# A change to a kernel

A Trainium2 kernel in raw Bass. Each change is traced through the code before it is run; then its result is given, and at the end why.

## The inputs

From the reference program:

~~~python
D_MODEL = 1024
BATCH = 1
SEQ = 1024
DEPTH = 1
PLE_DIM = 256
EPS = 1e-6
N_HEADS = 8
QK_NOPE = 64
QK_ROPE = 32
QK_HEAD = QK_NOPE + QK_ROPE
V_HEAD = 64
Q_LORA = 256
KV_LORA = 128
ROPE_THETA = 10000.0
Q_BLOCK = 128
ATTN_WIDTH = N_HEADS * V_HEAD
POOL_WINDOWS = (2, 4, 8, 16)
POOL_GROUPS = 4
POOL_WIDTH = 512
POOL_GROUP_DIM = POOL_WIDTH // POOL_GROUPS
N_EXPERTS = 32
TOP_K = 4
D_EXPERT = 1024
SWIGLU_ALPHA = 1.702
SWIGLU_LIMIT = 7.0
EXPERT_BLOCK = 128
IN_SPLITS = (Q_LORA, Q_LORA + KV_LORA, Q_LORA + KV_LORA + QK_ROPE,
             Q_LORA + KV_LORA + QK_ROPE + POOL_WIDTH)
IN_PROJ_WIDTH = Q_LORA + KV_LORA + QK_ROPE + POOL_WIDTH + 2 * D_MODEL
kernel_name = "hybrid_mla_pool_moe_ple_block"
~~~

The reference program's inputs, by name, type and shape:

~~~text
x: float32 [1, 1024, 1024]
p: float32 [1, 1, 1024, 256]
positions: int32 [1, 1024]
g_mix: float32 [1, 1024]
w_in: float32 [1, 1024, 2976]
g_q_lat: float32 [1, 256]
w_q_b: float32 [1, 256, 768]
g_kv_lat: float32 [1, 128]
w_kv_b: float32 [1, 128, 1024]
g_q_head: float32 [1, 96]
g_k_nope: float32 [1, 64]
g_k_rope: float32 [1, 32]
w_pool: float32 [1, 4, 128, 128]
pool_scale: float32 [1, 512]
w_attn_out: float32 [1, 512, 1024]
w_pool_out: float32 [1, 512, 1024]
w_o: float32 [1, 1024, 1024]
g_ffn: float32 [1, 1024]
w_router: float32 [1, 1024, 32]
b_router: float32 [1, 32]
w_gate_up: float32 [1, 32, 1024, 2048]
b_gate_up: float32 [1, 32, 2048]
w_down: float32 [1, 32, 1024, 1024]
b_down: float32 [1, 32, 1024]
g_ple: float32 [1, 1024]
w_ple_gate: float32 [1, 1024, 1024]
w_ple: float32 [1, 256, 1024]
~~~

## The kernel

This version passes the check below. Parts that the changes do not touch are left out, as marked.

~~~python
from contextlib import ExitStack
import numpy as np
import concourse.bass as bass
from concourse import mybir
ALU = mybir.AluOpType
ACT = mybir.ActivationFunctionType
AX = mybir.AxisListType
F32 = mybir.dt.float32
BF16 = mybir.dt.bfloat16
I32 = mybir.dt.int32
U32 = mybir.dt.uint32
P = 128
# ... lines 13 to 16 left out
TOP_K = 4
POOL_WINDOWS = (2, 4, 8, 16)
NEG = -1e30
BANK = 512
# ... lines 21 to 24 left out
def ahead_loop(eng, tiles, ready, begin, finish):
    def tile(n, b):
        begin(n, b)
        ready(n + 1, 1 - b)
        finish(n, b)
    ready(0, 0)
    tile(0, 0)
    with eng.Fori(0, tiles // 2 - 1) as i:
        tile(2 * i + 1, 1)
        tile(2 * i + 2, 0)
    begin(tiles - 1, 1)
    finish(tiles - 1, 1)
def nothing(n, b):
    pass
def pair_loop(eng, tiles, body, first=0):
    with eng.Fori(first // 2, tiles // 2) as i:
        for b in (0, 1):
            body(2 * i + b, b)
def view(arena, start, *dims):
    flat = arena[:, start:start + int(np.prod(dims))]
    if len(dims) == 1:
        return flat
    names = "abc"[:len(dims)]
    return flat.rearrange(
        f"p ({' '.join(names)}) -> p {' '.join(names)}", **{n: d for n, d in zip(names, dims)})
def build(nc, x, p, positions, g_mix, w_in, g_q_lat, w_q_b, g_kv_lat, w_kv_b, g_q_head, g_k_nope,
          g_k_rope, w_pool, pool_scale, w_attn_out, w_pool_out, w_o, g_ffn, w_router, b_router,
          w_gate_up, b_gate_up, w_down, b_down, g_ple, w_ple_gate, w_ple, out):
    S, D = x.shape[1:]
    T = S // P
    K = D // P
# ... lines 56 to 60 left out
    V = w_kv_b.shape[2] // H - NOPE
# ... lines 62 to 66 left out
    E = w_router.shape[2]
    FF = w_down.shape[2]
    KF = FF // P
    PLE = p.shape[3]
    KP = PLE // P
# ... lines 72 to 76 left out
    x2d, out2d = x[0], out[0]
    w_in, w_q_b, w_kv_b, w_attn_out, w_pool_out, w_o = (
        a[0] for a in (w_in, w_q_b, w_kv_b, w_attn_out, w_pool_out, w_o))
    w_gate_up, w_down, w_ple_gate, w_ple, p2d = w_gate_up[0], w_down[0], w_ple_gate[0], w_ple[0], p[0, 0]
    x1_dram = nc.dram_tensor("x1_rows", [S, D], F32).ap()
# ... lines 82 to 85 left out
    with ExitStack() as top:
        def sb(name, shape, dt=F32, ctx=top):
            return ctx.enter_context(nc.sbuf_tensor(name, shape, dt))
        arena_w = sb("arena_w", [P, 3 * 8192])
        arena_h = sb("arena_h", [P, 8192])
        arena_m = sb("arena_m", [P, 8192])
        arena_a = sb("arena_a", [P, 8192])
        ident = sb("ident", [P, P])
        gain_row = sb("gain_row", [P, D])
# ... lines 95 to 97 left out
        dest_all = sb("dest_all", [P, T, TOP_K], I32)
        gates_all = sb("gates_all", [P, T, TOP_K])
# ... lines 100 to 102 left out
        banks = [top.enter_context(nc.psum_tensor(f"bank{i}", [P, BANK], F32)) for i in range(8)]
        always = top.enter_context(nc.semaphore("always"))
        def wait_value(eng, sem, value):
            if not isinstance(value, int):
                value = eng.to_reg(value)
                eng.wait_ge(always, 1)
            eng.wait_ge(sem, value)
# ... lines 110 to 128 left out
            def sem(n):
                if n not in sems:
                    sems[n] = ctx.enter_context(nc.semaphore(f"{name}_{n}"))
                return sems[n]
# ... lines 133 to 135 left out
        def front():
            ctx, sem = stage("front")
            PAD = POOL_WINDOWS[-1]
            with ctx:
# ... lines 140 to 189 left out
                with nc.Block() as block:
# ... lines 191 to 197 left out
                        sp.dma_start(xt[1], x2d[P:2 * P, :]).then_inc(sem("x1"), 16)
# ... lines 199 to 222 left out
                                           base=0, pattern=[[-1, P]], channel_multiplier=1).then_inc(sem("ident"), 1)
# ... lines 224 to 276 left out
                        def turn(n):
                            pe.wait_ge(sem("xn_ready"), n + 1)
                            if n >= 2:
                                pe.wait_ge(sem("latT"), n - 1)
                            if n >= 3:
                                pe.wait_ge(sem("mixed"), n - 2)
                            for k in range(K):
                                t = pe.transpose((TP0, TP1)[k // 4][:, (k % 4) * P:(k % 4 + 1) * P],
                                                 xt[n % 2][:, k * P:(k + 1) * P], ident[:, :])
                            t.then_inc(sem("xT_psum"), 1)
# ... lines 287 to 343 left out
                        pe.wait_ge(sem("ident"), 1)
# ... lines 345 to 399 left out
                        def scale(n):
                            b = n % 2
                            act.wait_ge(sem(f"x{b}"), 16 * (n // 2 + 1))
                            act.activation(junk_x, xt[b], ACT.Square, scale=float(D) ** -0.5, accum_out=ms[b]).then_inc(sem("a_ms"), 1)
                            act.wait_ge(sem("a_ms"), n + 1)
                            act.activation(rms[b], ms[b], ACT.Sqrt, bias=eps[:, :]).then_inc(sem("rms"), 1)
                        def turn(n):
                            act.wait_ge(sem("xT_psum"), n + 1)
                            act.activation(hT[:, 0:4, columns(n)], TP0[:, :].rearrange("p (k t) -> p k t", t=P), ACT.Copy).then_inc(sem("hT_act"), 1)
# ... lines 409 to 482 left out
                        def gate(n, j, order):
                            act.wait_ge(sem("gates_psum"), order)
                            act.activation(gate_first[n][j], GATES[n][j][:, :], ACT.Sigmoid)
# ... lines 486 to 492 left out
                    def _(dve):
# ... lines 494 to 528 left out
                        def scale(n):
                            b = n % 2
                            dve.wait_ge(sem("rms"), n + 1)
                            dve.reciprocal(rstd[b], rms[b]).then_inc(sem("v_rstd"), 1)
                            if n == 0:
                                dve.wait_ge(sem("gain"), 16)
                            dve.wait_ge(sem("v_rstd"), n + 1)
                            dve.scalar_tensor_tensor(xt[b], xt[b], rstd[b], gain_row[:, :], ALU.mult, ALU.mult).then_inc(sem("xn_ready"), 1)
                        def turn(n):
                            dve.wait_ge(sem("xT_psum"), n + 1)
                            dve.tensor_copy(hT[:, 4:8, columns(n)], TP1[:, :].rearrange("p (k t) -> p k t", t=P)).then_inc(sem("hT_dve"), 1)
# ... lines 540 to 574 left out
                        def windows(n):
# ... lines 576 to 590 left out
                            for g, window in enumerate(POOL_WINDOWS):
                                first = PAD + (window if n == 0 else 0)
# ... lines 593 to 625 left out
        def attend():
            ctx, sem = stage("att")
            with ctx:
# ... lines 629 to 638 left out
                SCALE = float(1.0 / np.sqrt(HD))
                score = [banks[0:2], banks[2:4]]
                turn = banks[4:6]
                obank = banks[6:8]
                AHEAD = 2
                with nc.Block() as block:
                    @block.sync
                    def _(sp):
# ... lines 647 to 649 left out
                    def _(pool):
# ... lines 651 to 679 left out
                    def _(pe):
# ... lines 681 to 688 left out
                        def scores(h, b, s):
# ... lines 690 to 694 left out
                            for j in range(0, width, BANK):
                                w = min(BANK, width - j)
                                last = j + w == width
                                m = pe.matmul(score[s % 2][j // BANK][:, 0:w], qTh[b][0:HD, s * P:(s + 1) * P], kTh[b][0:HD, j:j + w],
                                              start=True, stop=not last, skip_group_check=True)
                            m = pe.matmul(score[s % 2][s // 4][:, w - P:w], identb[:, :], maskb[:, :], start=False, stop=True,
                                          skip_group_check=True)
# ... lines 702 to 746 left out
                    def _(act):
# ... lines 748 to 751 left out
                        def exps(h, s):
# ... lines 753 to 755 left out
                            pair = score[s % 2]
                            if two:
                                act.activation(prob[s % 2][:, 0:BANK], pair[0][:, :], ACT.Exp, bias=negmax[s % 2], scale=SCALE,
                                               accum_out=total[s % 2])
                                act.activation(prob[s % 2][:, BANK:(s + 1) * P], pair[1][:, 0:(s - 3) * P], ACT.Exp, bias=negmax[s % 2],
                                               scale=SCALE, accum_out=total2[s % 2]).then_inc(sem("exps"), 1)
                            else:
                                act.activation(prob[s % 2][:, 0:n1], pair[0][:, 0:n1], ACT.Exp, bias=negmax[s % 2], scale=SCALE,
                                               accum_out=total[s % 2]).then_inc(sem("exps"), 1)
# ... lines 765 to 780 left out
                        def keep_out(h, b, pair, half):
                            wait_value(act, sem("o_psum"), 2 * h + (half + 1))
                            rows = attnT[b * V:(b + 1) * V, bass.ds(pair, 1), :].rearrange("p o s -> p (o s)")
# ... lines 784 to 796 left out
                    def _(dve):
# ... lines 798 to 800 left out
                        def maxes(h, s):
                            wait_value(dve, sem("scores"), T * h + (s + 1))
                            pair = score[s % 2]
# ... lines 804 to 838 left out
        def merge():
            ctx, sem = stage("merge")
            with ctx:
                WB = 8192
# ... lines 843 to 846 left out
                sig = [[view(arena_w, WB + 6144 + 512 * (2 * n + j), BANK) for j in (0, 1)] for n in (0, 1)]
                prod = [[view(arena_w, WB + 8192 + 512 * (2 * n + j), BANK) for j in (0, 1)] for n in (0, 1)]
                with nc.Block() as block:
                    @block.sync
                    def _(sp):
# ... lines 852 to 855 left out
                        def load(c, b):
                            s = sem(f"w{b}")
                            sp.dma_start(wga[b], w_in[:, columns(GATE_A, c)].rearrange("(k p) n -> p k n", p=P)).then_inc(s, 16)
                            sp.dma_start(wgp[b], w_in[:, columns(GATE_P, c)].rearrange("(k p) n -> p k n", p=P)).then_inc(s, 16)
                            sp.dma_start(wya[b], w_attn_out[:, columns(0, c)].rearrange("(k p) n -> p k n", p=P)).then_inc(s, 16)
                            sp.dma_start(wyp[b], w_pool_out[:, columns(0, c)].rearrange("(k p) n -> p k n", p=P)).then_inc(s, 16)
# ... lines 862 to 869 left out
                    def _(pe):
                        def column(c, b):
                            wait_value(pe, sem(f"w{b}"), 32 * c + 32 * b)
                            for n in (0, 1):
                                ga, gp, ya, yp = banks[4 * n:4 * n + 4]
                                half = slice(n * BANK, (n + 1) * BANK)
# ... lines 876 to 894 left out
                    def _(act):
# ... lines 896 to 900 left out
                                    act.activation(sig[n][j], banks[4 * n + j][:, :], ACT.Sigmoid).then_inc(sem("sig"), 1)
# ... lines 902 to 906 left out
                    def _(dve):
# ... lines 908 to 913 left out
                                wait_value(dve, sem("sig"), 4 * c + (2 * n - 2))
# ... lines 915 to 924 left out
                    def _(pool):
# ... lines 926 to 931 left out
        def route():
            ctx, sem = stage("route")
            with ctx:
                w_out = view(arena_w, 0, K, D)
                xt = [view(arena_a, D * b, D) for b in (0, 1)]
                x1 = [view(arena_a, D * (2 + b), D) for b in (0, 1)]
                h2 = [view(arena_a, D * (4 + b), D) for b in (0, 1)]
                junk = view(arena_a, D * 6, D)
# ... lines 940 to 945 left out
                part = view(arena_h, 5130, 1)
                ms, rms, rstd = (view(arena_h, 5132 + j, 1) for j in range(3))
# ... lines 948 to 956 left out
                dst = [view(arena_h, 5576 + 4 * b, TOP_K).bitcast(I32) for b in (0, 1)]
# ... lines 958 to 970 left out
                key, cls, oh, first, shift_e, nit = (view(arena_a, 7840 + E * j, E) for j in range(6))
# ... lines 972 to 980 left out
                TB0, TB1, LG, RK = banks[4:8]
                with nc.Block() as block:
                    @block.sync
                    def _(sp):
# ... lines 985 to 991 left out
                        def store(n, b):
                            wait_value(sp, sem("h2_ready"), n + 1)
                            sp.dma_start(x1_dram[bass.ds(n * P, P), :], x1[b]).then_inc(sem("stored"), 16)
                            sp.dma_start(h2_dram[bass.ds(n * P, P), :], h2[b]).then_inc(sem("stored"), 16)
                            wait_value(sp, sem("stored"), 32 * n + 32)
                            sp.sem_inc(sem("rows_free"), 1)
                        sp.sem_inc(sem("rows_free"), 2)
# ... lines 999 to 1011 left out
                    def _(pool):
# ... lines 1013 to 1027 left out
                            wait_value(pool, sem("dst"), n + 1)
# ... lines 1029 to 1044 left out
                        pool.wait_ge(sem("stored"), 32 * T)
# ... lines 1046 to 1048 left out
                    def _(pe):
# ... lines 1050 to 1064 left out
                        def turn(n, b):
                            wait_value(pe, sem("h2_ready"), n + 1)
                            for k in range(K):
                                m = pe.transpose((TB0, TB1)[k // 4][:, (k % 4) * P:(k % 4 + 1) * P], h2[b][:, k * P:(k + 1) * P], ident[:, :])
                            m.then_inc(sem("h2T_psum"), 1)
# ... lines 1070 to 1088 left out
                    def _(act):
                        def norm(n, b):
                            wait_value(act, sem("x1_sum"), n + 1)
                            act.activation(junk, x1[b], ACT.Square, scale=float(D) ** -0.5, accum_out=ms).then_inc(sem("ms"), 1)
                            wait_value(act, sem("ms"), n + 1)
                            act.activation(rms, ms, ACT.Sqrt, bias=eps[:, :]).then_inc(sem("rms"), 1)
                        def keep(n, b):
                            wait_value(act, sem("h2T_psum"), n + 1)
                            act.activation(h2T[b][:, 0:4, :].rearrange("p k t -> p (k t)"), TB0[:, :], ACT.Copy).then_inc(sem("h2T"), 1)
# ... lines 1098 to 1111 left out
                    def _(dve):
# ... lines 1113 to 1123 left out
                        def norm(n, b):
                            wait_value(dve, sem("x1_psum"), n + 1)
                            wait_value(dve, sem(f"x{b}"), 8 * n + (16 - 8 * b))
                            wait_value(dve, sem("rows_free"), n + 1)
                            for j in (0, 1):
                                half = slice(j * BANK, (j + 1) * BANK)
                                m = dve.tensor_tensor(x1[b][:, half], banks[2 * b + j][:, :], xt[b][:, half], ALU.add)
                            m.then_inc(sem("x1_sum"), 1)
                            wait_value(dve, sem("rms"), n + 1)
                            dve.reciprocal(rstd, rms).then_inc(sem("rstd"), 1)
                            wait_value(dve, sem("rstd"), n + 1)
                            dve.scalar_tensor_tensor(h2[b], x1[b], rstd, gain_row[:, :], ALU.mult, ALU.mult).then_inc(sem("h2_ready"), 1)
# ... lines 1136 to 1160 left out
                            dve.tensor_copy(dst[b], destf).then_inc(sem("dst"), 1)
# ... lines 1162 to 1219 left out
        CT = CW // P
# ... lines 1221 to 1224 left out
        w_gu_here = [top.enter_context(nc.semaphore(f"w_gu{c}")) for c in range(CH)]
        w_dn_here = top.enter_context(nc.semaphore("w_dn"))
        def load_gate_up(eng, e, c):
            for w, at in ((wg, c * CW), (wu, FF + c * CW)):
                eng.dma_start(w[c], w_gate_up[bass.ds(e, 1)][:, :, at:at + CW].rearrange("o (k p) n -> p (o k) n", p=P)).then_inc(w_gu_here[c], 16)
        def load_down(eng, e):
            eng.dma_start(wd, w_down[bass.ds(e, 1)].rearrange("o (k p) n -> p (o k) n", p=P)).then_inc(w_dn_here, 16)
        REST = WIDTH - P
        xg = view(arena_a, 0, D)
        QUARTERS = P // REST
        QW = D // QUARTERS
        xq = view(arena_a, D, QW)
        idx_a = view(arena_m, 11 * WIDTH + 32, 1).bitcast(I32)
        idx_b = view(arena_m, 11 * WIDTH + 33, 1).bitcast(I32)
        idx_q = view(arena_m, 11 * WIDTH + 34, 1).bitcast(I32)
        rows_listed, rows_here, rows_split = (top.enter_context(nc.semaphore(n)) for n in ("rows_listed", "rows_here", "rows_split"))
        h2_quarters = h2_dram.rearrange("s (q w) -> (s q) w", w=QW)
        def gather_rows(pool, slot, i):
            pool.dma_start(idx_a, list_dram[bass.ds(slot, P), :]).then_inc(rows_listed, 16)
            for q in range(QUARTERS):
                pool.dma_start(idx_b[q * REST:(q + 1) * REST, :], list_dram[bass.ds(slot + P, REST), :]).then_inc(rows_listed, 16)
            wait_value(pool, rows_listed, 80 * i + 80)
            pool.tensor_scalar(idx_q, idx_b, float(QUARTERS), quarter[:, :], ALU.mult, ALU.add).then_inc(rows_split, 1)
            pool.indirect_dma_start(xg, None, h2_dram, bass.IndirectOffsetOnAxis(idx_a, 0)).then_inc(rows_here, 16)
# ... lines 1249 to 1254 stand in the diff
                y_a = view(arena_a, 2 * D, D)
                y_b = view(arena_a, 3 * D, 2, P)
                xT = view(arena_a, 4 * D, K, WIDTH)
                actT = view(arena_a, 4 * D + K * WIDTH, KF, WIDTH)
                gc, sg, gs = ([view(arena_m, WIDTH * (2 * j + b), WIDTH) for b in (0, 1)] for j in range(3))
                uc = [view(arena_m, WIDTH * (8 + j), WIDTH) for j in range(3)]
                bias = view(arena_m, 11 * WIDTH, 3 * K)
                yT = view(arena_m, 12 * WIDTH, K, P)
# ... lines 1263 to 1268 stand in the diff
                def n_items(eng):
                    return field(eng, 0, 2 + len(WIDTHS), E, E + S * TOP_K // WIDTH)
                with nc.Block() as block:
                    @block.sync
                    def _(sp):
                        def load(i):
                            e = field(sp, i, 0, 0, E - 1)
                            for c in range(CH):
                                wait_value(sp, sem("gu_psum"), KF * i + (CT * c + CT - KF))
                                load_gate_up(sp, e, c)
                            wait_value(sp, sem("dn_psum"), K * i)
# ... lines 1280 to 1290 stand in the diff
                        with pool.Fori(0, n) as i:
                            wait_value(pool, sem("x_psum"), 2 * i + 2)
                            gather_rows(pool, field(pool, i + 1, 1, 0, SLOTS - P), i + 1)
                    @block.tensor
                    def _(pe):
                        def turn_x(i, rest):
                            wait_value(pe, rows_here, 32 * i + 32)
                            if not isinstance(i, int):
                                wait_value(pe, sem("y_kept"), 3 * i)
                            if rest:
                                for h in (0, 1):
                                    pe.transpose(x_rest[:, h * P:(h + 1) * P], xq[:, h * P:(h + 1) * P], ident[:, :])
                            for j, bank in enumerate(x_bank):
                                for h in range(4):
                                    d = 4 * j + h
                                    m = pe.transpose(bank[:, h * P:(h + 1) * P], xg[:, d * P:(d + 1) * P], ident[:, :])
                                m.then_inc(sem("x_psum"), 1)
                        def gate_up(i, width):
                            wait_value(pe, sem("xT_act"), 2 * i + 2)
                            wait_value(pe, sem("xT_dve"), i + 1)
                            for f in range(KF):
                                c, at = f // CT, (f % CT) * P
                                if f % CT == 0:
                                    wait_value(pe, w_gu_here[c], 32 * i + 32)
                                if f >= 3:
                                    wait_value(pe, sem("gu_read"), KF * i + (f - 2))
# ... lines 1317 to 1323 left out
                        def down(i, width):
                            def part(d, k):
# ... lines 1326 to 1334 left out
                            part(0, KF - 1).then_inc(sem("dn_psum"), 1)
# ... lines 1336 to 1340 left out
                            for d in range(2, K):
                                wait_value(pe, sem("yT"), K * i + d)
                                for k in range(KF):
                                    m = part(d, k)
# ... lines 1345 to 1347 left out
                                if d == 4:
                                    wait_value(pe, sem("xT_act"), 2 * i + 4)
                                turn_y(K * i + d, d - 1, width > P)
                        def turn_y(before, d, rest):
                            wait_value(pe, sem("yT"), before + 1)
                            at = slice((d % 4) * P, (d % 4 + 1) * P)
                            if rest and d % 4 == 3:
                                h = d // 4
                                pe.transpose(YB[:, h * P:(h + 1) * P], yR[:, 4 * h:4 * h + 4, :].rearrange("p k t -> p (k t)"), ident[:, :])
                            pe.transpose(YA[:, at], yT[:, d, :], ident[:, :]).then_inc(sem("y_psum"), 1)
                        def item(i, width):
                            gate_up(i, width)
                            turn_x(i + 1, width > P)
                            down(i, width)
                        bounds = [field(pe, 0, 3 + j, j + 1, E + S * TOP_K // WIDTH) for j in range(len(WIDTHS))]
                        n = bounds[-1]
                        turn_x(0, True)
                        for first, end, width in zip([0] + bounds[:-1], bounds, WIDTHS):
# ... lines 1366 to 1371 stand in the diff
                            wait_value(act, sem("x_psum"), 2 * i + 1)
                            act.activation(xT[:, 0:4, 0:P], TX[:, :].rearrange("p (k t) -> p k t", t=P), ACT.Copy).then_inc(sem("xT_act"), 1)
                            act.activation(xT[:, :, P:WIDTH].rearrange("p (j h) r -> p h j r", h=2),
                                           x_rest[:, 0:2 * P].rearrange("p (h j r) -> p h j r", h=2, r=REST), ACT.Copy).then_inc(sem("xT_act"), 1)
                        n = n_items(act)
                        act.sem_inc(sem("stored"), 48)
                        act.sem_inc(sem("y_kept"), 3)
                        keep_x(0)
                        with act.Fori(0, n) as i:
                            for f in range(KF):
                                wait_value(act, sem("gc"), KF * i + (f + 1))
                                act.activation(sg[f % 2], gc[f % 2], ACT.Sigmoid, scale=SWIGLU_ALPHA).then_inc(sem("sg"), 1)
                            keep_x(i + 1)
                            wait_value(act, sem("stored"), 48 * i + 48)
                            for half in (0, 1):
                                wait_value(act, sem("y_psum"), K * i + (4 * half + 5))
                                at = slice(half * BANK, (half + 1) * BANK)
                                act.activation(y_a[:, at], YA[:, :], ACT.Copy).then_inc(sem("y_kept"), 1)
                            act.activation(y_b.rearrange("p h c -> p (h c)"), YB[:, 0:2 * P], ACT.Copy).then_inc(sem("y_kept"), 1)
                            row = field(act, i, 2, 0, ROWS)
                            wait_value(act, sem("y_kept"), 3 * i + 6)
                            act.dma_start(y_dram[bass.ds(row, P), :], y_a).then_inc(sem("stored"), 16)
                            for h in (0, 1):
                                to = y_dram[bass.ds(row + P, REST), h * BANK:(h + 1) * BANK]
                                act.dma_start(to.rearrange("r (j c) -> j r c", c=P), y_b[:, h, :]).then_inc(sem("stored"), 16)
                        wait_value(act, sem("stored"), 48 * n + 48)
                    @block.vector
                    def _(dve):
# ... lines 1400 to 1406 left out
                        with dve.Fori(0, n) as i:
                            e = field(dve, i, 0, 0, E - 1)
                            dve.tensor_copy(bias[:, 0:KF], bias_gu[:, bass.ds(e * (2 * KF), KF)])
                            dve.tensor_scalar(bias[:, KF:2 * KF], bias_gu[:, bass.ds(e * (2 * KF) + KF, KF)], 1.0, None, ALU.add)
                            dve.tensor_copy(bias[:, 2 * KF:2 * KF + K], bias_dn[:, bass.ds(e * K, K)]).then_inc(sem("bias"), 1)
                            wait_value(dve, sem("bias"), i + 1)
                            def swiglu(f):
                                wait_value(dve, sem("sg"), KF * i + (f + 1))
                                dve.tensor_tensor(gs[f % 2], gc[f % 2], sg[f % 2], ALU.mult).then_inc(sem("gs"), 1)
                                wait_value(dve, sem("gs"), KF * i + (f + 1))
                                dve.scalar_tensor_tensor(actT[:, f, :], uc[f % 3], 1.0 - SWIGLU_LIMIT, gs[f % 2], ALU.max, ALU.mult).then_inc(sem("act"), 1)
                            for f in range(KF):
                                wait_value(dve, sem("gu_psum"), KF * i + (f + 1))
                                bank = GU[f % 3]
                                dve.tensor_scalar(gc[f % 2], bank[:, 0:WIDTH], bias[:, f:f + 1], SWIGLU_LIMIT, ALU.add, ALU.min).then_inc(sem("gc"), 1)
                                dve.tensor_scalar(uc[f % 3], bank[:, WIDTH:2 * WIDTH], bias[:, KF + f:KF + f + 1], 1.0 + SWIGLU_LIMIT,
                                                  ALU.add, ALU.min).then_inc(sem("gu_read"), 1)
                                if f:
                                    swiglu(f - 1)
                            swiglu(KF - 1)
                            keep_x(i + 1)
                            for d in range(K):
                                wait_value(dve, sem("dn_psum"), K * i + (d + 1))
                                if d == 0:
                                    wait_value(dve, sem("y_psum"), K * i + 1)
                                dve.tensor_scalar(yR[:, d, :], DN[d % 2][:, P:WIDTH], bias[:, 2 * KF + d:2 * KF + d + 1], None, ALU.add)
# ... lines 1433 to 1575 stand in the diff
        route()
        experts()
        combine()
INS = ["x", "p", "positions", "g_mix", "w_in", "g_q_lat", "w_q_b", "g_kv_lat", "w_kv_b", "g_q_head",
       "g_k_nope", "g_k_rope", "w_pool", "pool_scale", "w_attn_out", "w_pool_out", "w_o", "g_ffn",
       "w_router", "b_router", "w_gate_up", "b_gate_up", "w_down", "b_down", "g_ple", "w_ple_gate", "w_ple"]
def kernel(**inputs):
# ... lines 1583 to 1595 left out
~~~

## The check

Each version is built for the chip and then run in the instruction-level simulator with its race detector on. The run must end, and the outputs must be finite and agree with the reference within bounds. A version can fail by a data race, a semaphore race, a deadlock, NaN or inf, wrong values, a read of memory that it has not written, or a refusal by the build. The simulator fills memory that was never written with NaN and refuses most reads of bytes that still belong to an earlier tile.

## Change 1, to the kernel above

~~~diff
--- before.py
+++ after.py
@@ -1249,6 +1249,17 @@
             wait_value(pool, rows_split, i + 1)
             pool.indirect_dma_start(xq, None, h2_quarters, bass.IndirectOffsetOnAxis(idx_q, 0)).then_inc(rows_here, 16)
             wait_value(pool, rows_here, 32 * i + 32)
+        w_emb = view(arena_m, 4096, KP, D)
+        p_rows = view(arena_m, 6144, T, PLE)
+        pT = view(arena_w, 22 * D, KP, S)
+        emb = view(arena_a, 0, T, D)
+        emb_made, emb_kept = (top.enter_context(nc.semaphore(n)) for n in ("emb_made", "emb_kept"))
+        def embed(pe, n, pair):
+            for j, bank in enumerate(pair):
+                for k in range(KP):
+                    m = pe.matmul(bank[:, :], pT[:, k, n * P:(n + 1) * P], w_emb[:, k, j * BANK:(j + 1) * BANK],
+                                  start=(k == 0), stop=(k == KP - 1))
+            m.then_inc(emb_made, 1)
         def experts():
             ctx, sem = stage("ex")
             with ctx:
@@ -1263,6 +1274,7 @@
                 yR = view(arena_m, 12 * WIDTH + K * P, K, REST)
                 GU, TX, DN, YA, YB = banks[0:3], banks[3], banks[4:6], banks[6], banks[7]
                 x_rest, x_bank = YB, (TX, YA)
+                p_bank = (TX, GU[2], DN[0], DN[1])
                 def field(eng, i, f, lo, hi):
                     where = i * ITEM_FIELDS + f
                     return eng.value_load(items[0:1, bass.ds(where, 1)], min_val=lo, max_val=hi)
@@ -1280,11 +1292,12 @@
                             load_down(sp, e)
                         sp.wait_ge(rows_here, 32)
                         sp.dma_start(view(arena_h, 0, K, D), w_ple_gate.rearrange("(k p) n -> p k n", p=P)).then_inc(sem("ple"), 16)
-                        sp.dma_start(view(arena_m, 4096, KP, D), w_ple.rearrange("(k p) n -> p k n", p=P)).then_inc(sem("ple"), 16)
+                        sp.dma_start(w_emb, w_ple.rearrange("(k p) n -> p k n", p=P)).then_inc(sem("ple"), 16)
+                        sp.dma_start(p_rows, p2d.rearrange("(t p) n -> p t n", p=P)).then_inc(sem("ple"), 16)
                         sp.dma_start(gain_row[:, :], g_ple[0].partition_broadcast(P)).then_inc(sem("ple"), 16)
                         with sp.Fori(1, n_items(sp)) as i:
                             load(i)
-                        sp.wait_ge(sem("ple"), 48)
+                        sp.wait_ge(sem("ple"), 64)
                     @block.gpsimd
                     def _(pool):
                         n = n_items(pool)
@@ -1366,6 +1379,16 @@
                             with pe.Fori(first, end) as i:
                                 item(i, width)
                         turn_y(K * n, K - 1, True)
+                        pe.wait_ge(sem("ple"), 64)
+                        wait_value(pe, sem("xT_act"), 2 * n + 2)
+                        wait_value(pe, sem("gu_read"), KF * n)
+                        for q, bank in enumerate(p_bank):
+                            half, k = q // 2, q % 2
+                            for j in range(4):
+                                m = pe.transpose(bank[:, j * P:(j + 1) * P], p_rows[:, 4 * half + j, k * P:(k + 1) * P], ident[:, :])
+                            m.then_inc(sem("p_psum"), 1)
+                        pe.wait_ge(sem("pT"), KP)
+                        embed(pe, 0, (GU[0], GU[1]))
                     @block.scalar
                     def _(act):
                         def keep_x(i):
@@ -1433,143 +1456,187 @@
                                 dve.tensor_scalar(yT[:, d, :], DN[d % 2][:, 0:P], bias[:, 2 * KF + d:2 * KF + d + 1], None, ALU.add
                                                   ).then_inc(sem("yT"), 1)
                             wait_value(dve, sem("yT"), K * i + (K + 1))
+                        for q, bank in enumerate(p_bank):
+                            half, k = q // 2, q % 2
+                            dve.wait_ge(sem("p_psum"), q + 1)
+                            dve.tensor_copy(pT[:, k, half * BANK:(half + 1) * BANK], bank[:, :]).then_inc(sem("pT"), 1)
         def combine():
             ctx, sem = stage("comb")
             with ctx:
                 w_gate = view(arena_h, 0, K, D)
-                w_emb = view(arena_m, 4096, KP, D)
                 yg = [[view(arena_w, D * (4 * b + j), D) for j in range(TOP_K)] for b in (0, 1)]
-                x1, x2, xn, outt = ([view(arena_w, D * (8 + 2 * j + b), D) for b in (0, 1)] for j in range(4))
-                xnT = [view(arena_w, D * (16 + b), K, P) for b in (0, 1)]
-                pt = [view(arena_m, 6144 + PLE * b, PLE) for b in (0, 1)]
-                pT = [view(arena_m, 6144 + PLE * (2 + b), KP, P) for b in (0, 1)]
-                sig, junk = view(arena_w, D * 20, D), view(arena_m, 0, D)
-                dst = [view(arena_w, D * 21 + 4 * b, TOP_K).bitcast(I32) for b in (0, 1)]
-                gts = [view(arena_w, D * 21 + 8 + 4 * b, TOP_K) for b in (0, 1)]
-                ms, rms, rstd = (view(arena_w, D * 21 + 16 + j, 1) for j in range(3))
-                TB0, TB1, TP = banks[0:3]
-                gate_bank, emb_bank = banks[4:6], banks[6:8]
+                x1, xn, outt, xnT_flat = ([view(arena_w, D * (8 + 2 * j + b), D) for b in (0, 1)] for j in range(4))
+                x2 = [view(arena_w, D * (16 + b), D) for b in range(3)]
+                sig, junk = view(arena_w, D * 19, D), view(arena_m, 0, D)
+                dst = [view(arena_w, D * 20 + 4 * b, TOP_K).bitcast(I32) for b in (0, 1)]
+                gts = [view(arena_w, D * 20 + 8 + 4 * b, TOP_K) for b in (0, 1)]
+                ms, rms, rstd = (view(arena_w, D * 20 + 16 + j, 1) for j in range(3))
+                TB = banks[2:4]
+                gate_banks = (banks[4:6], banks[6:8])
+                emb_banks = [banks[at:at + 2] for at in (0, 4, 6, 0, 4, 6, 0, 6)]
+                halves = [slice(j * BANK, (j + 1) * BANK) for j in (0, 1)]
+                def pieces(n):
+                    if n < T - 1:
+                        return halves
+                    return [halves[0], slice(BANK, BANK + BANK // 2), slice(BANK + BANK // 2, D)]
+                def gate_into(n, j, part):
+                    bank = gate_banks[n % 2][j] if j < 2 else gate_banks[(n + 1) % 2][0]
+                    return bank[:, 0:part.stop - part.start]
+                xnT = [view(arena_w, D * (14 + b), K, P) for b in (0, 1)]
                 with nc.Block() as block:
                     @block.sync
                     def _(sp):
-                        for b in (0, 1):
-                            if b:
-                                sp.wait_ge(sem("y0"), 64)
-                            sp.dma_start(x1[b], x1_dram[b * P:(b + 1) * P, :]).then_inc(sem(f"x{b}"), 16)
-                            sp.dma_start(pt[b], p2d[b * P:(b + 1) * P, :]).then_inc(sem(f"x{b}"), 16)
-                        def store(n, b):
-                            wait_value(sp, sem("out"), n + 1)
-                            sp.dma_start(out2d[bass.ds(n * P, P), :], outt[b]).then_inc(sem("stored"), 16)
-                            wait_value(sp, sem("stored"), 16 * n + 16)
-                            sp.sem_inc(sem("rows_free"), 1)
-                        sp.sem_inc(sem("rows_free"), 2)
-                        with sp.Fori(0, T // 2 - 1) as i:
-                            for b in (0, 1):
-                                wait_value(sp, sem("summed"), 2 * i + (b + 1))
-                                wait_value(sp, sem("xnT_psum"), 2 * i + (b + 1))
-                                rows = bass.ds(i * (2 * P) + (2 + b) * P, P)
-                                sp.dma_start(x1[b], x1_dram[rows, :]).then_inc(sem(f"x{b}"), 16)
-                                sp.dma_start(pt[b], p2d[rows, :]).then_inc(sem(f"x{b}"), 16)
-                                store(2 * i + b, b)
-                        store(T - 2, 0)
-                        store(T - 1, 1)
+                        def load(n):
+                            if n >= 2:
+                                sp.wait_ge(sem("summed"), n - 1)
+                            sp.dma_start(x1[n % 2], x1_dram[n * P:(n + 1) * P, :]).then_inc(sem(f"x{n % 2}"), 16)
+                        load(0)
+                        sp.wait_ge(sem("y0_3"), 16)
+                        load(1)
+                        for n in range(T):
+                            if n + 2 < T:
+                                load(n + 2)
+                            for j, part in enumerate(pieces(n)):
+                                sp.wait_ge(sem("out"), 2 * n + j + 1)
+                                sp.dma_start(out2d[n * P:(n + 1) * P, part], outt[n % 2][:, part]).then_inc(sem(f"stored{n % 2}"), 16)
+                        sp.wait_ge(sem("stored0"), 32 * (T // 2))
+                        sp.wait_ge(sem("stored1"), 32 * (T // 2) + 16)
                     @block.gpsimd
                     def _(pool):
-                        def gather(n, b):
-                            if not isinstance(n, int):
-                                wait_value(pool, sem("summed"), n - 1)
-                            pool.tensor_copy(gts[b], gates_all[:, bass.ds(n, 1), :].rearrange("p o k -> p (o k)")).then_inc(sem("dst"), 1)
-                            pool.tensor_copy(dst[b], dest_all[:, bass.ds(n, 1), :].rearrange("p o k -> p (o k)")).then_inc(sem("dst"), 1)
-                            wait_value(pool, sem("dst"), 2 * n + 2)
+                        for n in range(T):
+                            b = n % 2
+                            if n >= 2:
+                                pool.wait_ge(sem("summed"), n - 1)
+                            pool.tensor_copy(gts[b], gates_all[:, n, :]).then_inc(sem("dst"), 1)
+                            pool.tensor_copy(dst[b], dest_all[:, n, :]).then_inc(sem("dst"), 1)
+                            pool.wait_ge(sem("dst"), 2 * n + 2)
                             for j in range(TOP_K):
                                 pool.indirect_dma_start(yg[b][j], None, y_dram[0:ROWS, :], bass.IndirectOffsetOnAxis(dst[b][:, j:j + 1], 0)
-                                                        ).then_inc(sem(f"y{b}"), 16)
-                        gather(0, 0)
-                        gather(1, 1)
-                        pair_loop(pool, T, gather, first=2)
+                                                        ).then_inc(sem(f"y{b}_{j}"), 16)
                     @block.vector
                     def _(dve):
-                        def norm(n, b):
-                            wait_value(dve, sem(f"x{b}"), 16 * n + (32 - 16 * b))
-                            wait_value(dve, sem(f"y{b}"), 32 * n + (64 - 32 * b))
+                        def sum_rows(n):
+                            b = n % 2
+                            dve.wait_ge(sem(f"x{b}"), 16 * (n // 2 + 1))
                             for j in range(TOP_K):
                                 last = j == TOP_K - 1
-                                dve.scalar_tensor_tensor(x2[b], yg[b][j], gts[b][:, j:j + 1], x1[b] if j == 0 else x2[b],
+                                dve.wait_ge(sem(f"y{b}_{j}"), 16 * (n // 2 + 1))
+                                if j:
+                                    dve.wait_ge(sem("part"), 3 * n + j)
+                                dve.scalar_tensor_tensor(x2[n % 3], yg[b][j], gts[b][:, j:j + 1], x1[b] if j == 0 else x2[n % 3],
                                                          ALU.mult, ALU.add).then_inc(sem("summed" if last else "part"), 1)
-                                if last:
-                                    wait_value(dve, sem("summed"), n + 1)
-                                else:
-                                    wait_value(dve, sem("part"), 3 * n + (j + 1))
-                            wait_value(dve, sem("rms"), n + 1)
+                        def scale(n):
+                            dve.wait_ge(sem("rms"), n + 1)
                             dve.reciprocal(rstd, rms).then_inc(sem("rstd"), 1)
-                            wait_value(dve, sem("rstd"), n + 1)
-                            dve.scalar_tensor_tensor(xn[b], x2[b], rstd, gain_row[:, :], ALU.mult, ALU.mult).then_inc(sem("xn"), 1)
-                        def keep(n, b):
-                            wait_value(dve, sem("xnT_psum"), n + 1)
-                            dve.tensor_copy(xnT[b][:, 4:8, :].rearrange("p k t -> p (k t)"), TB1[:, :]).then_inc(sem("xnT"), 1)
-                        def finish(n, b):
-                            wait_value(dve, sem("sig"), 2 * n + 2)
-                            wait_value(dve, sem("emb_psum"), n + 1)
-                            wait_value(dve, sem("rows_free"), n + 1)
-                            for j in (0, 1):
-                                half = slice(j * BANK, (j + 1) * BANK)
-                                dve.tensor_tensor(outt[b][:, half], emb_bank[j][:, :], sig[:, half], ALU.mult).then_inc(sem("gated"), 1)
-                            wait_value(dve, sem("gated"), 2 * n + 2)
-                            dve.tensor_tensor(outt[b], outt[b], x2[b], ALU.add).then_inc(sem("out"), 1)
-                            wait_value(dve, sem("out"), n + 1)
-                        def ready(n, b):
-                            norm(n, b)
-                            keep(n, b)
-                        ahead_loop(dve, T, ready, nothing, finish)
+                            dve.wait_ge(sem("rstd"), n + 1)
+                            dve.scalar_tensor_tensor(xn[n % 2], x2[n % 3], rstd, gain_row[:, :], ALU.mult, ALU.mult).then_inc(sem("xn"), 1)
+                        def keep(n):
+                            dve.wait_ge(sem("xnT_psum"), n + 1)
+                            dve.tensor_copy(xnT_flat[n % 2][:, halves[1]], TB[1][:, :]).then_inc(sem("xnT_dve"), 1)
+                        def finish(n):
+                            b = n % 2
+                            if n == 0:
+                                dve.wait_ge(emb_kept, 2 * T)
+                            if n >= 2:
+                                dve.wait_ge(sem(f"stored{b}"), 32 * (n // 2))
+                            for j, part in enumerate(pieces(n)):
+                                dve.wait_ge(sem("sig"), 2 * n + j + 1)
+                                dve.tensor_tensor(outt[b][:, part], emb[:, n, part], sig[:, part], ALU.mult).then_inc(sem("gated"), 1)
+                                dve.wait_ge(sem("gated"), 2 * n + j + 1)
+                                dve.tensor_tensor(outt[b][:, part], outt[b][:, part], x2[n % 3][:, part], ALU.add).then_inc(sem("out"), 1)
+                        sum_rows(0)
+                        scale(0)
+                        keep(0)
+                        sum_rows(1)
+                        scale(1)
+                        keep(1)
+                        for n in range(T):
+                            if n + 2 < T:
+                                sum_rows(n + 2)
+                                scale(n + 2)
+                            finish(n)
+                            if n + 2 < T:
+                                keep(n + 2)
                     @block.scalar
                     def _(act):
-                        def norm(n, b):
-                            wait_value(act, sem("summed"), n + 1)
-                            act.activation(junk, x2[b], ACT.Square, scale=float(D) ** -0.5, accum_out=ms).then_inc(sem("ms"), 1)
-                            wait_value(act, sem("ms"), n + 1)
+                        def norm(n):
+                            act.wait_ge(sem("summed"), n + 1)
+                            if n:
+                                act.wait_ge(sem("rstd"), n)
+                            act.activation(junk, x2[n % 3], ACT.Square, scale=float(D) ** -0.5, accum_out=ms).then_inc(sem("ms"), 1)
+                            act.wait_ge(sem("ms"), n + 1)
                             act.activation(rms, ms, ACT.Sqrt, bias=eps[:, :]).then_inc(sem("rms"), 1)
-                        def keep(n, b):
-                            wait_value(act, sem("xnT_psum"), n + 1)
-                            act.activation(xnT[b][:, 0:4, :].rearrange("p k t -> p (k t)"), TB0[:, :], ACT.Copy).then_inc(sem("xnT"), 1)
-                            act.activation(pT[b].rearrange("p k t -> p (k t)"), TP[:, 0:KP * P], ACT.Copy).then_inc(sem("xnT"), 1)
-                        def gate(n, b):
-                            wait_value(act, sem("gate_psum"), n + 1)
-                            if isinstance(n, int) and n == T - 1:
-                                act.wait_ge(sem("out"), T - 1)
-                            for j in (0, 1):
-                                act.activation(sig[:, j * BANK:(j + 1) * BANK], gate_bank[j][:, :], ACT.Sigmoid).then_inc(sem("sig"), 1)
-                        def ready(n, b):
-                            norm(n, b)
-                            keep(n, b)
-                        ahead_loop(act, T, ready, nothing, gate)
+                        def keep(n):
+                            act.wait_ge(sem("xnT_psum"), n + 1)
+                            act.activation(xnT_flat[n % 2][:, halves[0]], TB[0][:, :], ACT.Copy).then_inc(sem("xnT_act"), 1)
+                        def keep_embedding(n):
+                            act.wait_ge(emb_made, n + 1)
+                            for half, bank in zip(halves, emb_banks[n]):
+                                act.activation(emb[:, n, half], bank[:, :], ACT.Copy).then_inc(emb_kept, 1)
+                        def gate(n):
+                            if n:
+                                act.wait_ge(sem("out"), 2 * n)
+                            for j, part in enumerate(pieces(n)):
+                                act.wait_ge(sem("gate_psum"), 2 * n + j + 1)
+                                act.activation(sig[:, part], gate_into(n, j, part), ACT.Sigmoid).then_inc(sem("sig"), 1)
+                        for n in range(4):
+                            keep_embedding(n)
+                        norm(0)
+                        keep_embedding(4)
+                        keep(0)
+                        keep_embedding(5)
+                        keep_embedding(6)
+                        norm(1)
+                        keep_embedding(7)
+                        keep(1)
+                        for n in range(T):
+                            if n + 2 < T:
+                                norm(n + 2)
+                            gate(n)
+                            if n + 2 < T:
+                                keep(n + 2)
                     @block.tensor
                     def _(pe):
-                        def turn(n, b):
-                            wait_value(pe, sem("xn"), n + 1)
-                            wait_value(pe, sem(f"x{b}"), 16 * n + (32 - 16 * b))
+                        def embedding(n):
+                            if n >= 3:
+                                pe.wait_ge(emb_kept, 2 * (n - 2) if n < T - 1 else 2 * (n - 1))
+                            embed(pe, n, emb_banks[n])
+                        def turn(n):
+                            pe.wait_ge(sem("xn"), n + 1)
+                            if n:
+                                pe.wait_ge(sem("xnT_act"), n)
+                                pe.wait_ge(sem("xnT_dve"), n)
                             for k in range(K):
-                                pe.transpose((TB0, TB1)[k // 4][:, (k % 4) * P:(k % 4 + 1) * P], xn[b][:, k * P:(k + 1) * P], ident[:, :])
-                            for k in range(KP):
-                                m = pe.transpose(TP[:, k * P:(k + 1) * P], pt[b][:, k * P:(k + 1) * P], ident[:, :])
+                                m = pe.transpose(TB[k // 4][:, (k % 4) * P:(k % 4 + 1) * P], xn[n % 2][:, k * P:(k + 1) * P], ident[:, :])
                             m.then_inc(sem("xnT_psum"), 1)
-                        def gate(n, b):
-                            wait_value(pe, sem("xnT"), 3 * n + 3)
-                            if not (isinstance(n, int) and n == 0):
-                                wait_value(pe, sem("sig"), 2 * n)
-                            for j in (0, 1):
-                                for k in range(K):
-                                    m = pe.matmul(gate_bank[j][:, :], xnT[b][:, k, :], w_gate[:, k, j * BANK:(j + 1) * BANK],
-                                                  start=(k == 0), stop=(k == K - 1))
+                        def gate(n, j):
+                            part = pieces(n)[j]
+                            if j == 2:
+                                pe.wait_ge(sem("sig"), 2 * n)
+                            for k in range(K):
+                                m = pe.matmul(gate_into(n, j, part), xnT[n % 2][:, k, :], w_gate[:, k, part],
+                                              start=(k == 0), stop=(k == K - 1))
                             m.then_inc(sem("gate_psum"), 1)
-                        def embed(n, b):
-                            if isinstance(n, int) and n == T - 1:
-                                pe.wait_ge(sem("out"), T - 1)
-                            for j in (0, 1):
-                                for k in range(KP):
-                                    m = pe.matmul(emb_bank[j][:, :], pT[b][:, k, :], w_emb[:, k, j * BANK:(j + 1) * BANK],
-                                                  start=(k == 0), stop=(k == KP - 1))
-                            m.then_inc(sem("emb_psum"), 1)
-                        ahead_loop(pe, T, turn, gate, embed)
+                        for n in range(1, 6):
+                            embedding(n)
+                        turn(0)
+                        embedding(6)
+                        for n in range(T):
+                            pe.wait_ge(sem("xnT_act"), n + 1)
+                            pe.wait_ge(sem("xnT_dve"), n + 1)
+                            if n == 0:
+                                pe.wait_ge(emb_kept, 2 * 5)
+                            if n == 1:
+                                pe.wait_ge(emb_kept, 2 * T)
+                            if n >= 2:
+                                pe.wait_ge(sem("sig"), 2 * n - 2)
+                            gate(n, 0)
+                            if n == 0:
+                                embedding(7)
+                            if n + 1 < T:
+                                turn(n + 1)
+                            for j in range(1, len(pieces(n))):
+                                gate(n, j)
         front()
         attend()
         merge()
~~~

### Trace

1. Hunks in order.
   - Build level: names `w_emb` (arena_m 4096..6144), `p_rows` (arena_m 6144..8192), `pT` (arena_w 22D..24D), `emb` (all of arena_a), semaphores `emb_made`, `emb_kept`, helper `embed`.
   - Experts: `p_bank` = banks 3, 2, 4, 5. SP adds a fourth `ple` DMA, and the count becomes 64. The PE tail transposes p and runs `embed(pe, 0, ...)` into banks 0 and 1. The DVE tail copies four banks to `pT`.
   - Combine: rewritten and unrolled. It has three `x2` buffers, one `y{b}_{j}` per gather, `stored0/1`, `emb_banks`, and a last tile in three pieces.

2. Experts, space. `QW = D // QUARTERS` with two 128-column transposes of `xq` gives QW 256, QUARTERS 4, REST 32, WIDTH 160. The printed arena_m views end at 12·160+1024+256 = 3200, below 4096. `p_rows` ends at 8192, the end of the arena. Where `bias_gu` and `items` live is left out; no printed view meets 6144..8192 in this stage. `pT` lies in the last 2D of arena_w, where weights may still be needed. DVE writes it only after `p_psum`, which PE raises after its last down matmul. MATMULs complete in program order, as the Trainium skill's TensorE page states, and SP loads only items below n, each used by PE first. No overlap in time.

3. Are the four p banks free when PE writes them?
   - TX: `keep_x` gives `xT_act` 2 per call, called n+1 times, so 2n+2 is the last read.
   - GU[2], and GU[0] and GU[1] for `embed`: `gu_read` reaches KF·n after the last DVE read.
   - DN: `turn_y(K * n, ...)` waits `yT` ≥ K·n+1. DVE's own closing wait, K·i+(K+1), shows that count is reached after the last item, so both DN banks are read.
   
   All three counts are reached, with no hang.

4. Does `pT` hold the right rows? q=0,1 fill half 0 for k=0,1; q=2,3 fill half 1. Column j·128 of a bank takes tile 4·half+j, matching `pT[:, k, half * BANK ...]`. `embed` of tile 0 waits `pT` ≥ 2, exactly half 0. Tiles 4 to 7 are read in the next block, after the block boundary that also separates `yg` from the expert weights. `w_emb` and `p_rows` are awaited by `ple` 64 = 4·16, a full total, as the DMA page requires. DVE reads bank 3 while PE writes bank 2, so no bank is shared.

5. Combine, space: yg 0..8D, x1 8-9, xn 10-11, outt 12-13, xnT 14-15, x2 16-18, sig 19, small 20, pT 22-23. All disjoint. `emb` covers the experts' xg, y_a, xT. The pool waits `rows_here`, ACT waits `stored` 48n+48, and the block ends before ACT writes `emb`.

6. Embedding banks start at 0,4,6,0,4,6,0,6. Tile 3 reuses tile 0's and waits `emb_kept` 2; tile 4 waits 4 (tile 1); tile 5 waits 6; tile 6 waits 8 (tile 3); tile 7 reuses tile 5's and waits 12. Gate 0 takes banks 4,5 after 10 (tile 4 kept). Gate 1 takes 6,7 after 16 (tile 7 kept). Banks 2,3 belong only to `TB`. `emb_made` is 1 from experts, then one per tile in order, matching `n + 1`. DVE waits `emb_kept` 16 before the first `emb` read.

7. Can the start-up deadlock?
   - PE: tiles 1..5, turn 0, tile 6, gate(0,0), tile 7, turn 1, gate(0,1).
   - ACT: keep tiles 0..3, norm 0, tile 4, keep 0, tiles 5,6, norm 1, tile 7, keep 1.
   - Turn 0 needs `xn` 1, from scale 0 after norm 0, which needs row 0 summed and, of the tiles, only 0..3. Tile 6 needs 8, present. Gate(0,0) needs 10 and both `xnT` at 1, present after keep 0. Tile 7 needs 12, from keep of tile 5. Norm 1 needs row 1 summed, which DVE does after its own keep 0. Keep 1 needs turn 1, after tile 7.
   
   The order closes with no cycle.

8. Middle trip, n=2. PE waits `sig` ≥ 2, so both halves of gate 0 are read before banks 4,5 are rewritten. It then runs gate(2,0), turn 3, gate(2,1). ACT runs norm 4, then gate 2 after `out` ≥ 4, so `sig` has been consumed. DVE runs sum 4, scale 4, finish 2 (after `stored0` ≥ 32, both pieces of tile 0), keep 4. SP issues load 4 after `summed` 3 and after both stores of tile 1. Each wait is met by an earlier step.

9. The old closing `wait_value(dve, sem("out"), n + 1)` is gone. Does `sum_rows(3)` overwrite `x2[0]` while finish 0's last add still reads it? Sum 3 first waits `x1` ≥ 32, from load 3. SP issues load 3 in trip 1, after waiting `out` 1 and 2 for the stores of tile 0. So the add is complete before the write. In general load m follows every `out` of tile m-3, the previous user of `x2[m % 3]`.

10. Other reuse.
    - `rstd`: scale n+1 follows keep n, whose `xnT_psum` implies `xn` n+1, so the previous reader is done.
    - `rms` and `ms`: norm n waits `rstd` n, which implies the Sqrt ended.
    - `xn[b]`: turn n-2 ended, seen by keep n-2.
    - `xnT`: keep n waits turn n, which PE issues after all of gate n-2.
    - `yg`, `gts`, `dst`, `x1`: `summed` n-1 covers tile n-2.
    - The in-place add waits `gated`, and partial sums wait `part` 3n+j. Rows 0..7 give 24 increments.

11. Last tile: piece 0 bank 6, piece 1 bank 7 (256 columns), piece 2 bank 4 after `sig` ≥ 14, all of tile 6. Counts 15, 16, 17 agree on `gate_psum`, `sig`, `gated` and `out`. `stored0` totals 8·16 = 128 = 32·4; `stored1` totals 9·16 = 144 = 128+16. No wait there can be met by a later tile, because a tile's store follows its own `finish`, which already waited.

12. Operand rules: DVE and ACT read PSUM in fp32; gpsimd touches only SBUF and DRAM; each matmul group stays in one bank with at most 512 columns. Each gather's semaphore has one DMA in flight, since the next gather waits `summed`. SP's `y0_3` ≥ 16 is met first by gather 0; gather 2's increment comes after DVE has waited for that one.

13. Weighing: no fault followed to an end. The riskiest new access is the reuse of `x2[n % 3]` without DVE's own wait, closed by SP's `sp.wait_ge(sem("out"), 2 * n + j + 1)` ahead of `load(n + 2)` in its next trip. Residual doubt is the unseen placement of `bias_gu` and `items` against `p_rows`. The forecast is a pass.

Verdict before the run: it passes the check (chance of passing: 85 in 100).

### Result

The version passed the check. It also gave the right result on a Trainium2 chip.

## Why change 1 passed

A near version failed with a data race:

~~~text
PsumBankConflict: PSUM bank conflict (core 0): Activation READ(bank7) and the earlier PE WRITE(bank7) both use PSUM bank 7, partitions 0-31, and nothing orders them: the earlier instruction is PE instruction #9048 and engine Activation is only synchronized with PE instructions through #9040.
Prior Instruction I-9393 :  PE Matmult out=[dt.float32@bank7_set+256:[[512, 128], [1, 256]]] in=[dt.float32@arena_h_set+7936:[[8192, 128], [1, 256]], dt.float32@arena_w_set+16256:[[24576, 128], [1, 128]]] start_tensor_calc=False stop_tensor_calc=True tile_size=(128, 128) tile_position=(0, 0)  update:S[comb_gate_psum]++1
[cut]
~~~

From that version to this one:

~~~diff
--- before.py
+++ after.py
@@ -1480,4 +1480,7 @@
                         return halves
                     return [halves[0], slice(BANK, BANK + BANK // 2), slice(BANK + BANK // 2, D)]
+                def gate_into(n, j, part):
+                    bank = gate_banks[n % 2][j] if j < 2 else gate_banks[(n + 1) % 2][0]
+                    return bank[:, 0:part.stop - part.start]
                 xnT = [view(arena_w, D * (14 + b), K, P) for b in (0, 1)]
                 with nc.Block() as block:
@@ -1576,6 +1579,5 @@
                             for j, part in enumerate(pieces(n)):
                                 act.wait_ge(sem("gate_psum"), 2 * n + j + 1)
-                                at = slice(part.start % BANK, part.start % BANK + part.stop - part.start)
-                                act.activation(sig[:, part], gate_banks[n % 2][part.start // BANK][:, at], ACT.Sigmoid).then_inc(sem("sig"), 1)
+                                act.activation(sig[:, part], gate_into(n, j, part), ACT.Sigmoid).then_inc(sem("sig"), 1)
                         for n in range(4):
                             keep_embedding(n)
@@ -1608,11 +1610,12 @@
                                 m = pe.transpose(TB[k // 4][:, (k % 4) * P:(k % 4 + 1) * P], xn[n % 2][:, k * P:(k + 1) * P], ident[:, :])
                             m.then_inc(sem("xnT_psum"), 1)
-                        def gate(n, parts):
-                            for part in parts:
-                                at = slice(part.start % BANK, part.start % BANK + part.stop - part.start)
-                                for k in range(K):
-                                    m = pe.matmul(gate_banks[n % 2][part.start // BANK][:, at], xnT[n % 2][:, k, :], w_gate[:, k, part],
-                                                  start=(k == 0), stop=(k == K - 1), skip_group_check=True)
-                                m.then_inc(sem("gate_psum"), 1)
+                        def gate(n, j):
+                            part = pieces(n)[j]
+                            if j == 2:
+                                pe.wait_ge(sem("sig"), 2 * n)
+                            for k in range(K):
+                                m = pe.matmul(gate_into(n, j, part), xnT[n % 2][:, k, :], w_gate[:, k, part],
+                                              start=(k == 0), stop=(k == K - 1))
+                            m.then_inc(sem("gate_psum"), 1)
                         for n in range(1, 6):
                             embedding(n)
@@ -1628,10 +1631,11 @@
                             if n >= 2:
                                 pe.wait_ge(sem("sig"), 2 * n - 2)
-                            gate(n, pieces(n)[:1])
+                            gate(n, 0)
                             if n == 0:
                                 embedding(7)
                             if n + 1 < T:
                                 turn(n + 1)
-                            gate(n, pieces(n)[1:])
+                            for j in range(1, len(pieces(n))):
+                                gate(n, j)
         front()
         attend()
~~~

The change is most exposed at the last tile, n = 7, whose second half is split into two 256-column pieces so that the Sigmoid of one can run while PE computes the next. That overlap is safe only if the pieces lie in different PSUM banks.

`bank = gate_banks[n % 2][j] if j < 2 else gate_banks[(n + 1) % 2][0]` gives banks 6, 7 and 4. Before writing bank 4, PE runs `pe.wait_ge(sem("sig"), 2 * n)`, that is 14, the count after both Sigmoids of tile 6, the last readers of banks 4 and 5.

The near version indexed by `part.start // BANK`, so pieces 1 and 2 both fell in bank 7, at columns 0 and 256. ACT waited only for `gate_psum` 16. The message shows PE writing `bank7_set+256` as #9048, while Activation was synchronized only through #9040: eight matmuls earlier, exactly the K = 8 of the third piece.

The deciding rule is in the message and on the Trainium skill's PSUM page: two engines may not use one bank and quadrant at once, disjoint columns included. That page reports a hardware error for TensorE writes against ScalarE reads; no chip run of the near version is shown here.

The trace in hindsight. The forecast was right. Step 11 decides it: it places the last pieces in banks 6, 7 and 4 and ties the bank 4 write to `sig` 14. It does not say that sharing bank 7 would have been a conflict, and step 13 ranks the `x2[n % 3]` reuse as riskier; step 9 closes that reuse correctly.

Recounted: the `out` and `gate_psum` totals of 17, `stored0` 128, `stored1` 144, 24 `part` increments and the `emb_kept` thresholds all agree. 

Steps 2 and 3 rest partly on left-out lines: the places of `bias_gu`, `items` and the expert weights, and the initial `yT` increment. The pass settles the doubt about `bias_gu` and `items` against `p_rows` for this run.

To carry over. When a matmul output is split into pieces so that another engine reads one piece while PE writes the next, check that the pieces lie in different PSUM banks (or at least in different quadrants), and that PE waits for the last reader of any bank it borrows.
